# A change to a kernel

A Trainium2 kernel in raw Bass. Each change is traced through the code before it is run; then its result is given, and at the end why.

## The inputs

From the reference program:

~~~python
D_MODEL = 1024
BATCH = 1
SEQ = 512
DEPTH = 1
EPS = 1e-6
A_GROUPS = 8
A_GROUP_DIM = D_MODEL // A_GROUPS
A_WIDTH = A_GROUPS * A_GROUP_DIM
CHUNK = 128
B_HEADS = 8
B_HEAD_DIM = D_MODEL // 16
B_V_DIM = 2 * B_HEAD_DIM
QK_WIDTH = B_HEADS * 2 * B_HEAD_DIM
B_WIDTH = B_HEADS * B_V_DIM
Q_BLOCK = 128
IN_COLS = 2 * A_WIDTH + 2 * QK_WIDTH + B_WIDTH
N_GROUPS = 4
EXPERTS_PER_GROUP = 8
N_EXPERTS = N_GROUPS * EXPERTS_PER_GROUP
TOP_K = 2
D_EXPERT = D_MODEL // 4
MOE_BLOCK = 128
CHUNK_2 = 64
SB_BLOCK = 128
DN_HEADS = 4
DN_DK = 128
DN_DV = 128
DN_CONV = 4
SB_HEADS = 8
SB_DH = 64
DN_WIDTH = DN_HEADS * DN_DV
SB_WIDTH = SB_HEADS * SB_DH
N_BRANCH = 2
A_QKV1 = 2 * DN_HEADS * DN_DK + DN_WIDTH
A_Z1 = A_QKV1 + DN_WIDTH
A_B1 = A_Z1 + DN_HEADS
A_A1 = A_B1 + DN_HEADS
B_QKV1 = A_A1 + 3 * SB_WIDTH
B_Z1 = B_QKV1 + SB_WIDTH
G1 = B_Z1 + N_BRANCH * D_MODEL
PROJ_WIDTH = G1
_drawn_inputs = setup_inputs
def setup_inputs(seed=0):
    out = dict(first_inputs(seed))
    for name, value in second_inputs(seed + 1).items():
        if name != "x":
            out[name + "_2"] = value
    return out
def setup_inputs(seed=0):
    import zlib
    import numpy as np
    out = dict(_drawn_inputs(seed))
    spreads = {}
    factors = {'v_norm_g': 3.841,
     'b_s': 3.051,
     'q_norm_g': 4.395,
     'k_norm_g': 2.943,
     'lambda_k1': 5.281,
     'lambda_q2': 5.657,
     'sub_norm_g': 4.047,
     'b_gate': 3.865,
     'b_rg': 6.009,
     'b_re': 4.889,
     'norm_gain_2': 5.877,
     'b_gate_2': 8.0,
     'dn_out_gain_2': 8.0,
     'sb_q_gain_2': 8.0,
     'sb_k_gain_2': 8.0}
    for name, (base, spread) in spreads.items():
        noise = np.random.default_rng([zlib.crc32(name.encode()), seed]).standard_normal(out[name].shape)
        drawn = base * np.exp(spread * noise) if base else spread * noise
        out[name] = __import__('jax').numpy.asarray(drawn.astype(out[name].dtype))
    for name, factor in factors.items():
        out[name] = (out[name] * factor).astype(out[name].dtype)
    return out
~~~

## The kernel

This version passes the check below. Parts that the changes do not touch are left out, as marked.

~~~python
import collections
from contextlib import ExitStack
import concourse.bass as bass
import concourse.mybir as mybir
F32 = mybir.dt.float32
F32R = mybir.dt.float32r
I32 = mybir.dt.int32
U32 = mybir.dt.uint32
ALU = mybir.AluOpType
ACT = mybir.ActivationFunctionType
AX_X = mybir.AxisListType.X
MUL, ADD, SUB, MAX, MIN = ALU.mult, ALU.add, ALU.subtract, ALU.max, ALU.min
P = 128
BANKS = 8
BANK = 512
EPS = 1e-6
NEG = -1.0e30
class Signal:
    def __init__(self, sem, step=1):
        self.sem, self.step, self.count, self.at, self.counting = sem, step, 0, {}, True
    def mark(self, *event):
        self.count += self.step
        if event:
            assert self.counting or self.at[event] >= self.count, event
            if self.counting:
                self.at[event] = self.count
        return self.sem, self.step
    def also(self, *event):
        if self.counting:
            self.at[event] = self.count
    def now(self):
        return self.sem, self.count
    def __getitem__(self, event):
        event = event if isinstance(event, tuple) else (event,)
# ... lines 35 to 38 left out
    def wait_ge(self, sem, value):
        if value > self.past.get(sem.name, 0):
            self.past[sem.name] = value
            self.e.wait_ge(sem, value)
# ... lines 43 to 54 left out
class Banks:
    def __init__(self):
        self.of = {}
        self.begin()
    def begin(self):
        self.full, self.inside, self.before = collections.deque(range(BANKS)), [None] * BANKS, {}
    def take(self, key):
        b = self.full.popleft()
        self.before[key], self.inside[b], self.of[key] = self.inside[b], key, b
    def filled(self, key):
        self.full.append(self.of[key])
def build(nc, x, norm1_g, w_in, v_norm_g, w_s, b_s, q_norm_g, k_norm_g, lambda_q1, lambda_k1,
# ... lines 67 to 71 left out
    sb = lambda name, shape, dt=F32: ctx.enter_context(nc.sbuf_tensor(name, shape, dt))
    SEQ, D = x.shape[1], x.shape[2]
    NT = SEQ // P
    KD = D // P
    HB = 4
# ... lines 77 to 86 left out
    EXTRA = (SEQ * TOPK) // (CAP + 1)
# ... lines 88 to 90 left out
    DH, DK = a_log_2.shape[1], 128
# ... lines 92 to 94 left out
    LEVELS = 6
    NB = 2 * DH
    N16 = NT * DH
# ... lines 98 to 104 stand in the diff
    raw = sb("raw", [P, NR, UNIT])
    whi = sb("whi", [P, NS, UNIT], F32R)
    wlo = sb("wlo", [P, NS, UNIT], F32R)
    hthi = sb("hthi", [P, KD, SEQ], F32R)
    htlo = sb("htlo", [P, KD, SEQ], F32R)
    with nc.sbuf_tensor("y_plain", [P, 2, KD, SEQ], F32) as y_plain:
        pass
    yhi = sb("yhi", [P, KD, SEQ], F32R)
    ylo = sb("ylo", [P, KD, SEQ], F32R)
    m_all = sb("merged", [P, KD * SEQ])
    W = sb("work", [P, 4, UNIT])
    T = sb("scratch", [P, 5632])
# ... lines 117 to 122 left out
    PS = ctx.enter_context(nc.psum_tensor("PS", [P, BANKS, BANK], F32))
# ... lines 124 to 154 left out
    def column(name, ap, n):
        at = v_at[0]
# ... lines 157 to 159 left out
    for name, ap, n in (
# ... lines 161 to 167 left out
        at = column(name, ap, n)
        column_loads.append((vrows[at:at + n, :], ap))
    for name, g in (("q1", q_norm_g), ("k1", k_norm_g), ("q2", sb_q_gain_2), ("k2", sb_k_gain_2)):
        at = column(name, g, 1)
        for half in range(2):
            column_loads.append((vrows[at:at + 1, 64 * half:64 * half + 64], g))
    assert v_at[0] <= P
    g1, gv, bg, g2, g3, bg2 = (columns[n] for n in ("g1", "gv", "bg", "g2", "g3", "bg2"))
# ... lines 176 to 200 left out
    ba, dta = small(NT, NB), small(2 * DH)
# ... lines 202 to 209 left out
    xv = x.rearrange("b (i p) d -> p (b i) d", p=P)
    xs = W[:, 0:2, :].rearrange("p a n -> p (a n)").rearrange("p (i d) -> p i d", i=NT)
    xw = W[:, 2:4, :].rearrange("p a n -> p (a n)").rearrange("p (i d) -> p i d", i=NT)
# ... lines 213 to 219 stand in the diff
    def matrix(name, src, rows_, c0):
        unit[name] = len(units), rows_ // BANK
# ... lines 222 to 224 left out
    def expert_up(n):
        unit["up", n] = len(units), 2
        for kh in range(2):
            units.append([
                (lambda a, j=j: a.rearrange("p (j k f) -> p j k f", j=2, k=HB)[:, j],
                 w[0, n].rearrange("(p k) f -> p k f", k=KD)[:, HB * kh:HB * kh + HB, :])
# ... lines 231 to 243 left out
    for half in range(2):
# ... lines 245 to 292 left out
    def split_place(j):
# ... lines 294 to 296 left out
        if s == NS + 2:
            return tuple(a[:, HB:2 * HB, :].rearrange("p k n -> p (k n)") for a in (yhi, ylo))
        at = slice(HB * (s - NS), HB * (s - NS) + HB)
        return tuple(a[:, at, :].rearrange("p k n -> p (k n)") for a in (hthi, htlo))
# ... lines 301 to 317 stand in the diff
        return PS[:, bank.of[key] if not pe.counting else 0, :]
    def emptied(key):
        done = ("out", *(key or ()))
        return ve[done] if done in ve.at else ac[done] if done in ac.at else (pe.sem, 0)
# ... lines 322 to 328 left out
    dist, dist_i = T[:, 0:BANK], W[:, 3, 0:BANK].bitcast(I32)
# ... lines 330 to 334 left out
    qT = W[:, 1, :].rearrange("p (c n) -> p c n", c=HB)
    kT = W[:, 2, :].rearrange("p (c n) -> p c n", c=HB)
# ... lines 337 to 342 stand in the diff
    iot_i, toki = SI[:, 0:CAP], SI[:, 64:64 + NT]
    slot_i = SI[:, 72:72 + 2 * NT]
# ... lines 345 to 366 left out
    NAT = tiles(W[:, 0:3, :].rearrange("p a n -> p (a n)"))
# ... lines 368 to 370 left out
    bat = T[0:NB, 3584:3584 + SEQ]
# ... lines 372 to 375 left out
    places += [y_plain[:, a, n, :] for a in range(2) for n in range(KD)]
    places = [heads(a) for a in places]
    S, vn = places.pop(0), places.pop(0)
    sets = [places[12:24], places[0:12]]
# ... lines 380 to 386 stand in the diff
    sq_out = T[:, 0:UNIT]
    tmp2 = T[:, UNIT:UNIT + 2 * BANK].rearrange("p (u n) -> p u n", u=2)
# ... lines 389 to 393 left out
    widths = [SEQ - P * j for j in range(NT)]
    offs = [sum(widths[:j]) for j in range(NT)]
    SPW = sum(widths)
# ... lines 397 to 402 left out
    def tensor(e):
        on = Waits(e)
        def fresh(*key):
            bank.take(key)
            on.wait_ge(*emptied(bank.before[key]))
            return PS[:, bank.of[key], :]
# ... lines 409 to 411 left out
        def passes(o, lh, ll, rh, rl, start, stop):
            e.matmul(o, lh, rh, start=start, stop=False)
            e.matmul(o, lh, rl, start=False, stop=False)
            return e.matmul(o, ll, rh, start=False, stop=stop)
        def normalise(tag):
            on.wait_ge(*po["ident"])
            on.wait_ge(*ve[tag, "xs"])
            for k in range(KD):
                ps = fresh(tag, k)
# ... lines 421 to 423 left out
                bank.filled((tag, k))
                if tag == "n2" and k:
                    router(k - 1)
        def router(k):
            on.wait_ge(*wr_got["all"])
            on.wait_ge(*ve["out", "n2", k])
# ... lines 430 to 488 stand in the diff
            kt = n * HB
            for c in range(HB):
                cols = slice(c * P, c * P + P)
                ps = fresh(name, b, c)
                for kk in range(kt):
                    wh, wl = parts[kk // HB]
                    on.wait_ge(*ve["lo", j0 + kk // HB])
                    on.wait_ge(*ready)
                    m = passes(ps, hthi[:, kk, cols], htlo[:, kk, cols], wh[:, kk % HB, :], wl[:, kk % HB, :],
                               kk == 0, kk == kt - 1)
# ... lines 499 to 506 left out
        on.wait_ge(*vec_got["all"])
        on.wait_ge(*po["ident"])
        ps = fresh("vectors")
        e.transpose(ps[:, 0:P], vrows[:, :], ident).then_inc(*pe.mark("vectors"))
        bank.filled(("vectors",))
        normalise("n1")
        h_ready = ve["out", "n1", KD - 1]
# ... lines 514 to 549 left out
        def scores(b, n):
# ... lines 551 to 567 left out
        def times_v(b, n):
# ... lines 569 to 578 left out
            if i == NT - 1:
                bank.filled(("o", b, h))
        def finish(b, n):
# ... lines 582 to 584 left out
            ps = fresh("yb", b * 4 + h)
            on.wait_ge(*ve["out", "o", b, h])
            for i in range(NT):
# ... lines 588 to 600 stand in the diff
                on.wait_ge(*ve["lam"])
                e.matmul(ps[:, 0:1], ones[0:1, :], lam3[0:1, :], start=True, stop=True).then_inc(*pe.mark("nlam"))
                bank.filled(("nlam",))
                product("ua", 1, True, yhi, ylo, by_k=lambda k: ve["ya", k])
            product("k", half, False, hthi, htlo, h_ready)
            turn_block("q", half, W[:, 0, :], ve["q", half, "normed"])
# ... lines 607 to 612 stand in the diff
                next(beside, None)
                next(beside, None)
                if 0 <= n - 2 < STEPS:
                    turn_weights(half, n - 2)
# ... lines 617 to 629 stand in the diff
        normalise("n2")
        router(KD - 1)
        for i in range(NT):
            m = e.matmul(PS[0:NG + NE, bank.of["logits",], i * P:i * P + P], router_bias, ones[0:1, :], start=False,
                         stop=i == NT - 1)
        m.then_inc(*pe.mark("logits"))
        bank.filled(("logits",))
        ps = fresh("lg")
# ... lines 638 to 643 left out
        ps = fresh("rank")
        rp = ps[:, 0:(NT + 1) * NE].rearrange("p (i e) -> p i e", i=NT + 1)
        on.wait_ge(*ve["both"])
        on.wait_ge(*po["upper"])
# ... lines 648 to 653 left out
        ps = fresh("info")
# ... lines 655 to 675 left out
        def up(n):
            u, j0 = n % 2, unit["up", n][0]
            ps = fresh("up", n)
            for kh in range(2):
                j = j0 + kh
                wh, wl = (a.rearrange("p (j k f) -> p j k f", j=2, k=HB) for a in split_place(j))
                on.wait_ge(*ve["lo", j])
                on.wait_ge(*ve["tokens", n])
                for k in range(HB):
                    kk = kh * HB + k
# ... lines 686 to 690 left out
        def down(n):
            u, j = n % 2, unit["down", n][0]
            wh, wl = (a.rearrange("p (k n) -> p k n", k=2) for a in split_place(j))
            for half in range(2):
                bank.take(("down", n, half))
            for half in range(2):
                cols, key = slice(half * BANK, half * BANK + BANK), ("down", n, half)
# ... lines 698 to 722 left out
        with e.If(v):
            more = Waits(e)
            for j in range(EXTRA):
# ... lines 726 to 741 left out
                for half in range(2):
                    cols = slice(half * BANK, half * BANK + BANK)
# ... lines 744 to 748 left out
        h_ready = ve["out", "n3", KD - 1]
# ... lines 750 to 762 left out
        ps = fresh("ba")
# ... lines 764 to 768 left out
        ps = fresh("dta")
# ... lines 770 to 773 left out
        ps = fresh("bat")
# ... lines 775 to 781 left out
        ps = fresh("sums")
# ... lines 783 to 883 left out
        chains, beside = [chain(0), chain(1)], beside_steps()
# ... lines 885 to 889 left out
        for _ in beside:
# ... lines 891 to 899 left out
        def product_around(name, b, hi, lo, ready, early):
            j0, n = unit[name, b]
            for c in range(HB):
                bank.take((name, b, c))
            for kh in range(2):
                j = j0 + kh
                wh, wl = halves(j)
                for c in range(HB):
                    key = name, b, c
# ... lines 909 to 912 left out
                    for k in range(HB):
                        kk, cols = kh * HB + k, slice(c * P, c * P + P)
# ... lines 915 to 989 left out
    def vector(e):
        on = Waits(e)
        tt, ts, stt = e.tensor_tensor, e.tensor_scalar, e.scalar_tensor_tensor
# ... lines 993 to 998 left out
        def split():
            j = next_unit[0]
            next_unit[0] += 1
            hi, lo = split_place(j)
            on.wait_ge(*ac["hi", j])
            tt(lo, raw_place(j), as_f32(hi), SUB).then_inc(*ve.mark("lo", j))
# ... lines 1005 to 1009 left out
        def inverse_root(tag, n):
            v, _, y, h = (rms_tmp[:, i * 32:i * 32 + n] for i in range(4))
# ... lines 1012 to 1019 left out
        def normalise(tag, gains, before=()):
# ... lines 1021 to 1048 left out
        e.tensor_copy(vcols, inside("vectors")[:, 0:P]).then_inc(*ve.mark("out", "vectors"))
# ... lines 1050 to 1101 left out
            e.tensor_copy(dist, dist_i).then_inc(*ve.mark("dist"))
        def scores(b, n):
# ... lines 1104 to 1132 left out
        def normalise_head(b, n):
# ... lines 1134 to 1141 left out
            if b * 4 + h:
                on.wait_ge(*pe["yb", b * 4 + h - 1])
            tt(tiles(ON), tiles(inside("o", b, h)), bc(r, [P, NT, P]), MUL).then_inc(*ve.mark("out", "o", b, h))
        def finish(b, n):
            h, i = steps[n]
            if i < NT - 1:
                return
            hh = b * 4 + h
            on.wait_ge(*ac["yb hi", hh])
# ... lines 1151 to 1168 stand in the diff
                gains_and_distances()
                split()
                split()
            split()
            split()
            group_norm("k", half, f"k{half}", W[:, 3, :], SQ, HD)
# ... lines 1175 to 1180 stand in the diff
                next(beside, None)
                next(beside, None)
# ... lines 1183 to 1189 stand in the diff
                    finish(half, n - 5)
# ... lines 1191 to 1197 stand in the diff
            for b in range(2):
                for _ in range(halves):
                    split()
                for c in range(HB):
# ... lines 1202 to 1208 stand in the diff
                    tt(mg[:, k, :], mg[:, k, :], tmp, ADD).then_inc(*ve.mark(event, "sum", k))
                    if c:
# ... lines 1211 to 1221 stand in the diff
            split()
            for c in range(HB):
                cols = slice(b * BANK, b * BANK + BANK)
                on.wait_ge(*pe["wo", b, c])
                on.wait_ge(*xw_got["all"])
                tt(x1[:, c, cols], inside("wo", b, c), xw[:, c, cols], ADD).then_inc(*ve.mark("out", "wo", b, c))
# ... lines 1228 to 1234 left out
        on.wait_ge(*po["count"])
# ... lines 1236 to 1301 left out
        cur, step = 0, 1
        while step < NE:
# ... lines 1304 to 1306 left out
            cur, step = 1 - cur, 2 * step
# ... lines 1308 to 1350 left out
        for n in range(2):
            of = slice(n * NT, (n + 1) * NT)
# ... lines 1353 to 1392 left out
        for _ in range(LENT_SPLIT):
# ... lines 1394 to 1415 left out
        with e.If(v):
            more = Waits(e)
            for j in range(EXTRA):
# ... lines 1419 to 1430 left out
                for half in range(2):
                    cols = slice(half * BANK, half * BANK + BANK)
# ... lines 1433 to 1505 left out
        for n in range(2):
            part, tag = NAT[:, :, n * NH:(n + 1) * NH], f"len{n}"
# ... lines 1508 to 1635 left out
        chains, beside = [chain(0), chain(1)], beside_steps()
# ... lines 1637 to 1641 left out
        for _ in beside:
# ... lines 1643 to 1679 left out
        def stick_out(pair):
            on.wait_ge(*pe["yb2", pair])
            tt(OUT_, inside("yb2", pair), ZB[:, pair, :], MUL).then_inc(*ve.mark("out", "yb2", pair))
            on.wait_ge(*ac["yb2 hi", pair])
            tt(ylo[:, 4 + pair, :], OUT_, as_f32(yhi[:, 4 + pair, :]), SUB).then_inc(*ve.mark("yb2", pair))
# ... lines 1685 to 1696 left out
        for b in range(2):
            split()
            for c in range(HB):
# ... lines 1700 to 1702 left out
                tt(mg[:, k, :], inside("u2a", b, c), gate[:, k, :], MUL).then_inc(*ve.mark("out", "u2a", b, c))
        ve.also("first merged")
# ... lines 1705 to 1711 stand in the diff
                    split()
            for c in range(HB):
                cols = slice(b * BANK, b * BANK + BANK)
                on.wait_ge(*pe["out", b, c])
                on.wait_ge(*x2_got["all"])
                tt(xw[:, c, cols], inside("out", b, c), xw[:, c, cols], ADD).then_inc(*ve.mark("result", b, c))
                ve.also("out", "out", b, c)
    def scalar(e):
        on = Waits(e)
# ... lines 1721 to 1723 left out
        def act(o, i, f, bias=0.0, scale=1.0, accum_out=None):
            need = {ACT.Exp: "natural_log_exp_and_others", ACT.Ln: "natural_log_exp_and_others",
                    ACT.Sigmoid: "sigmoid_and_others"}.get(f)
            if need and need != table[0]:
                table[0] = need
                e.preload_act_table_set(need)
            if accum_out is None:
                return e.activation(o, i, f, bias=bias, scale=scale)
            return e.activation(o, i, f, bias=bias, scale=scale, accum_out=accum_out)
        def split():
            j = next_unit[0]
            next_unit[0] += 1
            hi, _ = split_place(j)
            on.wait_ge(*raw_got[raw_slot[j]][j])
            if split_prior[j] is not None:
                on.wait_ge(*pe["unit", split_prior[j]])
            if split_slot[j] >= NS and split_prior[j] is None:
                on.wait_ge(*pe["info"])
            act(hi, raw_place(j), ACT.Copy).then_inc(*ac.mark("hi", j))
        def root(tag, n):
            v, l, y, _ = (rms_tmp[:, i * 32:i * 32 + n] for i in range(4))
# ... lines 1745 to 1748 left out
        def normalise(tag, gains, ready, before=()):
# ... lines 1750 to 1816 left out
        def turn_weights(b, n):
# ... lines 1818 to 1822 left out
            act(AT[:, n % 2, 0:w], inside("weights", b, n)[:, 0:w], ACT.Copy).then_inc(
# ... lines 1824 to 1840 left out
        def finish(b, n):
            h, i = steps[n]
            if i < NT - 1:
                return
            hh = b * 4 + h
# ... lines 1846 to 1872 stand in the diff
            if half:
                free = [pe["yb", 3], ve["weights", 0, STEPS - 1], pe["times v", 0, STEPS - 1],
                        pe["weights", 0, STEPS - 1], ve["out", "yb", 3]]
            else:
# ... lines 1877 to 1882 stand in the diff
                    split()
                    for c in range(HB):
                        on.wait_ge(*pe["ua", b, c])
                        act(mg[:, b * HB + c, :], inside("ua", b, c), ACT.Copy).then_inc(*ac.mark("out", "ua", b, c))
# ... lines 1887 to 1889 left out
            natural_block("k", half, W[:, 3, :], SQ, [ve["q", half, "normed"], ve["dist"], po["dist"]])
            root(f"k{half}", 32)
            split()
            split()
# ... lines 1894 to 1899 stand in the diff
                if 0 <= n - 2 < STEPS:
                    turn_weights(half, n - 2)
# ... lines 1902 to 1908 stand in the diff
                    finish(half, n - 5)
# ... lines 1910 to 1921 stand in the diff
                    split()
                for c in range(HB):
                    k = b * HB + c
                    on.wait_ge(*ve[event, "sum", k])
                    on.wait_ge(*free)
                    act(hthi[:, k, :], mg[:, k, :], ACT.Copy).then_inc(*ac.mark(event, "hi", k))
        merge_second(2, "merged", pe["gb", 1, HB - 1])
# ... lines 1929 to 1936 left out
        def bring(n):
# ... lines 1938 to 1940 left out
            act(GHI[:, n % 2], HF, ACT.Copy).then_inc(*ac.mark("tokens hi", n))
        def hand_over(n):
            on.wait_ge(*pe["hidden", n])
            act(HHI[:, n % 2], inside("hidden", n)[:, 0:2 * CAP].rearrange("p (k n) -> p k n", k=2),
                ACT.Copy).then_inc(*ac.mark("hidden hi", n))
# ... lines 1946 to 1950 left out
        def down(n):
# ... lines 1952 to 1954 left out
            for half in range(2):
                cols = slice(half * BANK, half * BANK + BANK)
# ... lines 1957 to 1962 left out
        for _ in range(LENT_SPLIT):
# ... lines 1964 to 2038 left out
        act(ab, ab, ACT.Ln, bias=1.0).then_inc(*ac.mark())
# ... lines 2040 to 2098 left out
        def beside_steps():
            before = None
            for name in ("qb", "kb"):
                dst = tiles(beside_nat[name])
                for c in range(HB):
# ... lines 2104 to 2111 left out
                    before = "sums", name, c
# ... lines 2113 to 2122 left out
        chains, beside = [chain(0), chain(1)], beside_steps()
# ... lines 2124 to 2128 left out
        for _ in beside:
# ... lines 2130 to 2142 left out
        def stick_softplus(h, j):
# ... lines 2144 to 2151 left out
            act(l, l, ACT.Ln, bias=1.0).then_inc(*ac.mark("softplus", h, j))
# ... lines 2153 to 2161 left out
        for h in range(SBH + 1):
            for j in backward:
# ... lines 2164 to 2167 left out
                if j == NT - 2 and h and (h - 1) % 2:
# ... lines 2169 to 2172 left out
                    act(OUT_, inside("stick out", pair), ACT.Copy).then_inc(*ac.mark("out", "stick out", pair))
                if j == 0 and h and h % 2 == 0:
                    pair = (h - 1) // 2
                    on.wait_ge(*ve["out", "yb2", pair])
                    act(yhi[:, 4 + pair, :], OUT_, ACT.Copy).then_inc(*ac.mark("yb2 hi", pair))
        gates("g2a", bg2, 0, [pe["stick values", SBH - 1], pe["yb2", 3]])
# ... lines 2179 to 2185 stand in the diff
    def gpsimd(e):
        on = Waits(e)
        def settle():
            on.wait_ge(*po.now())
        e.memset(ident, 0.0).then_inc(*po.mark())
        settle()
        e.affine_select(out=ident, in_=ident, compare_op=ALU.not_equal, fill=1.0, base=0, pattern=[[-1, P]],
                        channel_multiplier=1).then_inc(*po.mark("ident"))
        settle()
        e.memset(ones, 1.0).then_inc(*po.mark("ones"))
        settle()
        e.affine_select(out=upper, in_=ones, compare_op=ALU.is_gt, fill=0.0, base=0, pattern=[[1, P]],
                        channel_multiplier=-1).then_inc(*po.mark("upper"))
        on.wait_ge(*ws_got["all"])
        e.affine_select(out=wsn, in_=wsn, compare_op=ALU.is_ge, fill=0.0, base=0, pattern=[[0, G_A], [-1, P]],
                        channel_multiplier=1).then_inc(*po.mark("spatial"))
        e.memset(zrows, 0.0).then_inc(*po.mark())
        settle()
        for n in range(8):
            e.dma_start(y_dram[NE * CAP:, :].rearrange("(n p) d -> n p d", n=8)[n], zrows).then_inc(*yz_put.mark())
        yz_put.also("all")
# ... lines 2207 to 2209 left out
        e.iota(dist_i, pattern=[[1, BANK]], base=-(SEQ - P), channel_multiplier=-1).then_inc(*po.mark("iota"))
        on.wait_ge(*ve["dist"])
        e.affine_select(out=dist, in_=dist, compare_op=ALU.is_ge, fill=NEG, base=SEQ - P, pattern=[[-1, BANK]],
# ... lines 2213 to 2222 stand in the diff
            on.wait_ge(*xn_put["all"])
            if n > 2:
                on.wait_ge(*pe["bring", n - 3])
            e.indirect_dma_start(out=XG[:, u, :], out_offset=None, in_=xn_dram,
                                 in_offset=bass.IndirectOffsetOnAxis(ap=idx[:, n:n + 1], axis=0)).then_inc(
                *xg_got[u].mark(n))
# ... lines 2229 to 2234 left out
        on.wait_ge(*pe["unit", TWO - 1])
        on.wait_ge(*yo_put[0][NE - 2])
        on.wait_ge(*yo_put[1][NE - 1])
        v = e.value_load(ov_ids[0:1, EXTRA:EXTRA + 1], min_val=0, max_val=EXTRA)
        with e.If(v):
            more = Waits(e)
            for j in range(EXTRA):
                if j:
                    more.wait_ge(*ov_y[j - 1])
                e.indirect_dma_start(out=oxg, out_offset=None, in_=xn_dram,
                                     in_offset=bass.IndirectOffsetOnAxis(ap=idx[:, NE + j:NE + j + 1], axis=0)
                                     ).then_inc(*ov_xg.mark(j))
            more.wait_ge(*ov_y[EXTRA - 1])
        for i in range(NT):
            for n in range(2):
                e.indirect_dma_start(out=YG[:, i, n, :], out_offset=None, in_=y_dram,
                                     in_offset=bass.IndirectOffsetOnAxis(ap=slot_u[:, n * NT + i:n * NT + i + 1],
                                                                         axis=0)).then_inc(*y_got[i].mark(n))
        on.wait_ge(*ve["out", "n3", KD - 1])
        ii, jj = T[:, 0:P].bitcast(I32), T[:, P:2 * P].bitcast(I32)
        e.iota(ii, pattern=[[1, P]], base=0, channel_multiplier=0).then_inc(*po.mark())
        e.iota(jj, pattern=[[0, P]], base=0, channel_multiplier=1).then_inc(*po.mark("distance"))
    def sync(e):
        on = Waits(e)
        def load(j):
            if raw_prior[j] is not None and raw_prior[j] < LATE <= j and raw_slot[j]:
                on.wait_ge(*pe["turned", "kb" if raw_slot[j] == 2 else "qb", 0, HB - 1])
            elif raw_prior[j] is not None:
                on.wait_ge(*ve["lo", raw_prior[j]])
# ... lines 2264 to 2266 left out
            for place, src in units[j]:
                e.dma_start(place(raw_place(j)), src).then_inc(*raw_got[raw_slot[j]].mark(j))
        for i in range(NT):
            e.dma_start(m_all[:, i * D:(i + 1) * D], xv[:, i, :]).then_inc(*x_got[i].mark(i))
        on.wait_ge(*ve["rows"])
        for place, src in column_loads + row_loads:
            e.dma_start(place, src).then_inc(*vec_got.mark())
        vec_got.also("all")
        e.dma_start(wba, W_IN2[:, B_A:B_A + NB].rearrange("(k p) n -> p k n", p=P)).then_inc(*ba_got.mark("all"))
        for j in range(NR + NS):
            load(j)
        e.dma_start(wsn, w_s[0].rearrange("g t s -> t g s")).then_inc(*ws_got.mark())
# ... lines 2279 to 2296 stand in the diff
        on.wait_ge(*ve["n2", "xs"])
        e.dma_start(xn_dram.rearrange("(i p) d -> p i d", p=P), xs).then_inc(*xn_put.mark("all"))
# ... lines 2299 to 2302 left out
        on.wait_ge(*pe["unit", TWO - 1])
        on.wait_ge(*yo_put[0][NE - 2])
        on.wait_ge(*yo_put[1][NE - 1])
        on.wait_ge(*yz_put["all"])
        v = e.value_load(ov_ids[0:1, EXTRA:EXTRA + 1], min_val=0, max_val=EXTRA)
        with e.If(v):
            more = Waits(e)
            for j in range(EXTRA):
# ... lines 2311 to 2317 left out
                more.wait_ge(*ov_ve["down", j, 1])
                e.dma_start(y_dram[(NE + j) * CAP:(NE + j + 1) * CAP, :], oxg).then_inc(*ov_y.mark(j))
            more.wait_ge(*ov_y[EXTRA - 1])
        on.wait_ge(*ve["x2", NT - 1])
# ... lines 2322 to 2330 left out
        for b in range(2):
            for c in range(HB):
                cols = slice(b * BANK, b * BANK + BANK)
# ... lines 2334 to 2342 left out
    with nc.Block() as block:
        @block.sync
        def _(e):
            sync(e)
        @block.tensor
        def _(e):
            tensor(e)
        @block.vector
        def _(e):
            vector(e)
        @block.scalar
        def _(e):
            scalar(e)
        @block.gpsimd
        def _(e):
# ... lines 2358 to 2364 left out
def kernel(**inputs):
# ... lines 2366 to 2370 left out
    for name in INPUTS:
        a = np.ascontiguousarray(inputs[name])
        arrays[f"in_{name}"] = a
        args.append(nc.dram_tensor(f"in_{name}", a.shape, mybir.dt.from_np(a.dtype),
                                   kind="ExternalInput").ap())
# ... lines 2376 to 2380 left out
~~~

## The check

Each version is built for the chip and then run in the instruction-level simulator with its race detector on. The run must end, and the outputs must be finite and agree with the reference within bounds. A version can fail by a data race, a semaphore race, a deadlock, NaN or inf, wrong values, a read of memory that it has not written, or a refusal by the build. The simulator fills memory that was never written with NaN and refuses most reads of bytes that still belong to an earlier tile.

## Change 1, to the kernel above

~~~diff
--- before.py
+++ after.py
@@ -98,7 +98,7 @@
     NH = DH * DK
     xn_dram = nc.dram_tensor("xn_scratch", [SEQ, D], F32, kind="Internal").ap()
     y_dram = nc.dram_tensor("y_scratch", [SLOTS, D], F32, kind="Internal").ap()
-    gate_dram = nc.dram_tensor("gate_scratch", [2, KD, P, SEQ], F32, kind="Internal").ap()
+    gate_dram = nc.dram_tensor("gate_scratch", [KD, P, SEQ], F32, kind="Internal").ap()
     x2_dram = nc.dram_tensor("x2_scratch", [SEQ, D], F32, kind="Internal").ap()
     NR, NS = 3, 2
     LENT_RAW, LENT_SPLIT = 2, 3
@@ -213,7 +213,8 @@
     x1 = m_all[:, :].rearrange("p (i d) -> p i d", i=NT)
     mg = m_all[:, :].rearrange("p (k n) -> p k n", k=KD)
     gate = W[:, 0:2, :].rearrange("p a n -> p (a n)").rearrange("p (k n) -> p k n", k=KD)
-    gate_a = W[:, 2:4, :].rearrange("p a n -> p (a n)").rearrange("p (k n) -> p k n", k=KD)
+    gate_a = [y_plain[:, k // HB, HB + k % HB, :] for k in range(KD)]
+    gate_b = W[:, 1:3, :].rearrange("p a n -> p (a n)").rearrange("p (k n) -> p k n", k=KD)
     h2t = W[:, 2:4, :].rearrange("p a n -> p (a n)").rearrange("p (k n) -> p k n", k=KD)
     merge_tmp = T[:, 4608:4608 + 2 * BANK].rearrange("p (a n) -> p a n", a=2)
     units, unit = [], {}
@@ -301,17 +302,18 @@
     pe, ve, ac, po = (Signal(sem(f"{n}_done")) for n in ("tensor", "vector", "scalar", "pool"))
     landing = lambda name: Signal(sem(f"{name}_landed"), 16)
     x_got = [landing(f"x_tile{i}") for i in range(NT)]
-    vec_got, ba_got, ws_got, yz_put, wr_got, gate_got, xw_got, xn_put, x2_put, x2_got, out_put = (
-        landing(n) for n in ("vectors", "ba", "spatial", "zeros", "router", "gate", "xw", "xn", "x2", "x2w", "out"))
+    vec_got, ba_got, ws_got, yz_put, wr_got, xw_got, xn_put, x2_put, x2_got, out_put = (
+        landing(n) for n in ("vectors", "ba", "spatial", "zeros", "router", "xw", "xn", "x2", "x2w", "out"))
     raw_got = [landing(f"raw{s}") for s in range(NR + LENT_RAW)]
     gate_put = [landing(f"gate_out{i}") for i in range(2)]
+    gate_got = [landing(f"gate_in{b}") for b in range(2)]
     xg_got = [landing(f"tokens{i}") for i in range(3)]
     yo_put = [landing(f"expert_out{i}") for i in range(2)]
     y_got = [landing(f"y_tile{i}") for i in range(NT)]
     ov_pe, ov_ve, ov_ac = (Signal(sem(f"over_{n}")) for n in ("tensor", "vector", "scalar"))
     ov_xg, ov_w, ov_y = (landing(f"over_{n}") for n in ("tokens", "weights", "rows"))
-    signals = [pe, ve, ac, po, *x_got, vec_got, ba_got, ws_got, yz_put, wr_got, gate_got, xw_got, xn_put, x2_put,
-               x2_got, out_put, *raw_got, *gate_put, *xg_got, *yo_put, *y_got, ov_pe, ov_ve, ov_ac, ov_xg, ov_w,
+    signals = [pe, ve, ac, po, *x_got, vec_got, ba_got, ws_got, yz_put, wr_got, xw_got, xn_put, x2_put,
+               x2_got, out_put, *raw_got, *gate_put, *gate_got, *xg_got, *yo_put, *y_got, ov_pe, ov_ve, ov_ac, ov_xg, ov_w,
                ov_y]
     bank = Banks()
     def inside(*key):
@@ -337,6 +339,9 @@
     vN = tiles(W[:, 0, :])
     steps = [(h, i) for h in range(4) for i in range(NT)]
     STEPS = len(steps)
+    AHEAD = 2
+    SPLITS = (18, 34, 50, 66)
+    GATED = 2 * KD * HB
     wr = T[:, 0:KD * (NG + NE)].rearrange("p (k n) -> p k n", k=KD)
     lgt = W[0:NG + NE, 3, 0:SEQ]
     lg = tmp_(NT, NG + NE)
@@ -380,7 +385,6 @@
     beside_sq = places[24].rearrange("p h n -> p (h n)")
     beside_nat = {"qb": raw[:, 1, :], "kb": raw[:, 2, :]}
     PAUSE = 5
-    GAP = 6
     spread = lambda a, i: bc(by_tile(a, i), [P, DH, DK])
     each = lambda a: a.unsqueeze(1).broadcast_to([P, DH, P])
     O = NAT[:, :, 2 * NH:3 * NH]
@@ -430,59 +434,42 @@
             e.matmul(PS[0:NG + NE, bank.of["logits",], :], wr[:, k, :], h2t[:, k, :], start=k == 0, stop=False)
         def halves(j):
             return (a.rearrange("p (k n) -> p k n", k=HB) for a in split_place(j))
-        def product(name, b, turned, hi, lo, ready=None, by_k=None):
+        def part(name, b, kh, turned, hi, lo, ready=None, by_k=None):
             j0, n = unit[name, b]
-            kt = n * HB
+            j, last = j0 + kh, kh == n - 1
+            wh, wl = halves(j)
             for c in range(HB):
-                bank.take((name, b, c))
-            for kh in range(n):
-                j = j0 + kh
-                wh, wl = halves(j)
-                for c in range(HB):
-                    cols, key = slice(c * P, c * P + P), (name, b, c)
-                    ps = PS[:, bank.of[key], :]
-                    for k in range(HB):
-                        kk = kh * HB + k
-                        if k == 0:
-                            on.wait_ge(*ve["lo", j])
-                            if ready:
-                                on.wait_ge(*ready)
-                            if kh == 0:
-                                on.wait_ge(*emptied(bank.before[key]))
-                        if by_k:
-                            on.wait_ge(*by_k(kk))
-                        if turned:
-                            m = passes(ps, wh[:, k, cols], wl[:, k, cols], hi[:, kk, :], lo[:, kk, :],
-                                       kk == 0, kk == kt - 1)
-                        else:
-                            m = passes(ps, hi[:, kk, cols], lo[:, kk, cols], wh[:, k, :], wl[:, k, :],
-                                       kk == 0, kk == kt - 1)
-                    if kh == n - 1:
+                cols, key = slice(c * P, c * P + P), (name, b, c)
+                if kh == 0:
+                    bank.take(key)
+                ps = PS[:, bank.of[key], :]
+                for k in range(HB):
+                    kk = kh * HB + k
+                    on.wait_ge(*ve["lo", j])
+                    if ready:
+                        on.wait_ge(*ready)
+                    if kh == 0 and k == 0:
+                        on.wait_ge(*emptied(bank.before[key]))
+                    if by_k:
+                        on.wait_ge(*by_k(kk))
+                    if turned:
+                        m = passes(ps, wh[:, k, cols], wl[:, k, cols], hi[:, kk, :], lo[:, kk, :],
+                                   kk == 0, kk == n * HB - 1)
+                    else:
+                        m = passes(ps, hi[:, kk, cols], lo[:, kk, cols], wh[:, k, :], wl[:, k, :],
+                                   kk == 0, kk == n * HB - 1)
+                    if k == HB - 1 and last:
                         m.then_inc(*pe.mark(*key))
                         bank.filled(key)
-                    elif c == HB - 1:
+                        if c == HB - 1:
+                            pe.also("unit", j)
+                    elif k == HB - 1 and c == HB - 1:
                         m.then_inc(*pe.mark("unit", j))
-            pe.also("unit", j)
-        def product_in_steps(name, b, ready):
-            j0, n = unit[name, b]
-            parts = [tuple(halves(j0 + kh)) for kh in range(n)]
-            kt = n * HB
-            for c in range(HB):
-                cols = slice(c * P, c * P + P)
-                ps = fresh(name, b, c)
-                for kk in range(kt):
-                    wh, wl = parts[kk // HB]
-                    on.wait_ge(*ve["lo", j0 + kk // HB])
-                    on.wait_ge(*ready)
-                    m = passes(ps, wh[:, kk % HB, cols], wl[:, kk % HB, cols], hthi[:, kk, :], htlo[:, kk, :],
-                               kk == 0, kk == kt - 1)
-                    if kk < kt - 1:
-                        yield
-                m.then_inc(*pe.mark(name, b, c))
-                bank.filled((name, b, c))
-                yield
-            for kh in range(n):
-                pe.also("unit", j0 + kh)
+                    yield
+        def product(name, b, turned, hi, lo, ready=None, by_k=None, first=0):
+            for kh in range(first, unit[name, b][1]):
+                for _ in part(name, b, kh, turned, hi, lo, ready, by_k):
+                    pass
         def natural_in_steps(name, b, ready):
             j0, n = unit[name, b]
             parts = [tuple(halves(j0 + kh)) for kh in range(n)]
@@ -588,13 +575,17 @@
                 m = turn(ps[:, i * P:i * P + P], ON[:, i * P:i * P + P])
             m.then_inc(*pe.mark("yb", b * 4 + h))
             bank.filled(("yb", b * 4 + h))
+        yb_ready = lambda k: ve["out", "yb", k]
         def beside_attention(half):
             for b in range(2):
-                yield from product_in_steps(("ga", "gb")[half], b, h_ready)
-                for _ in range(GAP):
-                    yield
+                for kh in range(2):
+                    yield from part(("ga", "gb")[half], b, kh, True, hthi, htlo, h_ready)
+            if half == 0:
+                yield from part("q", 1, 0, False, hthi, htlo, h_ready)
+            else:
+                yield from part("ub", 0, 0, True, yhi, ylo, by_k=yb_ready)
         for half in range(2):
-            product("q", half, False, hthi, htlo, h_ready)
+            product("q", half, False, hthi, htlo, h_ready, first=half)
             if half == 0:
                 product("ua", 0, True, yhi, ylo, by_k=lambda k: ve["ya", k])
                 ps = fresh("nlam")
@@ -607,6 +598,8 @@
             product("v", half, False, hthi, htlo, h_ready)
             turn_block("k", half, W[:, 3, :], ve["k", half, "normed"])
             beside = beside_attention(half)
+            for _ in range(AHEAD):
+                next(beside)
             for n in range(STEPS + 5):
                 if n < STEPS:
                     scores(half, n)
@@ -617,13 +610,14 @@
                 next(beside, None)
                 if 0 <= n - 3 < STEPS:
                     times_v(half, n - 3)
-                next(beside, None)
+                if n < STEPS:
+                    next(beside, None)
                 if 0 <= n - 5 < STEPS:
                     finish(half, n - 5)
             for _ in beside:
                 pass
         for b in range(2):
-            product("ub", b, True, yhi, ylo, by_k=lambda k: ve["out", "yb", k])
+            product("ub", b, True, yhi, ylo, by_k=yb_ready, first=1 - b)
         for b in range(2):
             product("wo", b, False, hthi, htlo, by_k=lambda k: ve["merged", k])
         fresh("logits")
@@ -1151,18 +1145,19 @@
             stt(ylo[:, hh, :], inside("yb", hh), sg8, as_f32(yhi[:, hh, :]), MUL, SUB).then_inc(
                 *ve.mark("out", "yb", hh))
         def beside_attention(half):
-            for b in range(2):
-                for c in range(HB):
-                    for kk in range(KD):
-                        yield
-                for step in range(GAP):
-                    if step in (0, 2):
-                        split()
-                    yield
+            for step in range(GATED + KD * 2):
+                if step in SPLITS:
+                    split()
+                yield
         for half in range(2):
             split()
             split()
             group_norm("q", half, f"q{half}", W[:, 0, :], SQ, HD)
+            if half:
+                for k in range(KD):
+                    on.wait_ge(*ac["gate a", k])
+                    tt(mg[:, k, :], mg[:, k, :], gate_a[k], MUL).then_inc(*ve.mark())
+                ve.also("first merged 1")
             if half == 0:
                 split()
                 split()
@@ -1175,6 +1170,8 @@
             split()
             split()
             beside = beside_attention(half)
+            for _ in range(AHEAD):
+                next(beside)
             for n in range(STEPS + 5):
                 if n < STEPS:
                     scores(half, n)
@@ -1183,7 +1180,8 @@
                 if 0 <= n - 3 < STEPS:
                     normalise_head(half, n - 3)
                 next(beside, None)
-                next(beside, None)
+                if n < STEPS:
+                    next(beside, None)
                 if 0 <= n - 1 < STEPS:
                     combine(half, n - 1)
                 if 0 <= n - 5 < STEPS:
@@ -1191,7 +1189,7 @@
             for _ in beside:
                 pass
         ve.also("attention")
-        def merge_second(name, halves, event):
+        def merge_second(name, halves, event, gate):
             def low_part(k):
                 on.wait_ge(*ac[event, "hi", k])
                 tt(htlo[:, k, :], mg[:, k, :], as_f32(hthi[:, k, :]), SUB).then_inc(*ve.mark(event, k))
@@ -1202,7 +1200,7 @@
                     k = b * HB + c
                     tmp = merge_tmp[:, k % 2, :]
                     on.wait_ge(*pe[name, b, c])
-                    on.wait_ge(*ac[event, "gate"])
+                    on.wait_ge(*ac[event, "gate", k])
                     settle()
                     tt(tmp, inside(name, b, c), gate[:, k, :], MUL).then_inc(*ve.mark("out", name, b, c))
                     settle()
@@ -1211,11 +1209,7 @@
                         low_part(k - 1)
                     if c == HB - 1:
                         low_part(k)
-        for k in range(KD):
-            on.wait_ge(*ac["gate a", k])
-            tt(mg[:, k, :], mg[:, k, :], gate_a[:, k, :], MUL).then_inc(*ve.mark())
-        ve.also("first merged 1")
-        merge_second("ub", 2, "merged")
+        merge_second("ub", 2, "merged", gate_b)
         ve.also("merge end")
         for b in range(2):
             split()
@@ -1705,7 +1699,7 @@
         for b in range(2):
             split()
             split()
-        merge_second("u2b", 1, "merged2")
+        merge_second("u2b", 1, "merged2", gate)
         for b in range(2):
             for _ in range(2):
                 if next_unit[0] < UNITS:
@@ -1846,27 +1840,29 @@
             on.wait_ge(*pe["yb", hh])
             on.wait_ge(*ve["gains"])
             on.wait_ge(*pe["ua", 1, HB - 1])
+            if b:
+                on.wait_ge(*ve["first merged 1"])
             act(yhi[:, hh, :], inside("yb", hh), ACT.Copy, scale=sg8).then_inc(*ac.mark("yb hi", hh))
-        def gate_chunk(half, b, c):
-            name, k = ("ga", "gb")[half], b * HB + c
+        def gate_chunk(half, k):
+            name, b, c = ("ga", "gb")[half], k // HB, k % HB
             on.wait_ge(*pe[name, b, c])
-            if half or k > 1:
-                on.wait_ge(*gate_put[k % 2][half * KD + k - 2])
+            if half == 0:
+                on.wait_ge(*pe["ua", 1, HB - 1])
+                act(gate_a[k], inside(name, b, c), ACT.Copy).then_inc(*ac.mark("out", name, b, c))
+                return
+            if k > 1:
+                on.wait_ge(*gate_put[k % 2][k - 2])
             else:
-                on.wait_ge(*ve["dist"])
                 on.wait_ge(*yz_put["all"])
             act(merge_tmp[:, k % 2, :], inside(name, b, c), ACT.Copy).then_inc(*ac.mark("out", name, b, c))
         def beside_attention(half):
-            for b in range(2):
-                for c in range(HB):
-                    for kk in range(KD - 1):
-                        yield
-                    gate_chunk(half, b, c)
-                    yield
-                for step in range(GAP):
-                    if step in (0, 2):
-                        split()
-                    yield
+            for step in range(GATED + KD * 2):
+                if step in SPLITS:
+                    split()
+                at = step % (KD * HB) - HB * HB
+                if step < GATED and at >= 0 and at % HB == HB - 1:
+                    gate_chunk(half, step // (KD * HB) * HB + at // HB)
+                yield
         for half in range(2):
             split()
             split()
@@ -1877,6 +1873,9 @@
                 free = [pe["z", G_A - 1], ve["out", "z", G_A - 1]]
             natural_block("q", half, W[:, 0, :], SQ, free)
             root(f"q{half}", 32)
+            if half:
+                for k in range(KD):
+                    act(gate_a[k], gate_a[k], ACT.Sigmoid, bias=bg[:, k:k + 1]).then_inc(*ac.mark("gate a", k))
             if half == 0:
                 for b in range(2):
                     split()
@@ -1894,6 +1893,8 @@
             turn_block("k", half, W[:, 2, :], columns["k1"], [])
             natural_block("v", half, W[:, 0, :], None, [pe["turned", "q", half, HB - 1]])
             beside = beside_attention(half)
+            for _ in range(AHEAD):
+                next(beside)
             for n in range(STEPS + 5):
                 next(beside, None)
                 next(beside, None)
@@ -1902,7 +1903,8 @@
                 next(beside, None)
                 if 0 <= n - 3 < STEPS:
                     normalise_head(half, n - 3)
-                next(beside, None)
+                if n < STEPS:
+                    next(beside, None)
                 if 0 <= n - 1 < STEPS:
                     exponentials(half, n - 1)
                 if 0 <= n - 5 < STEPS:
@@ -1910,12 +1912,10 @@
             for _ in beside:
                 pass
         ac.also("attention")
-        on.wait_ge(*gate_got["all"])
         for k in range(KD):
-            act(gate_a[:, k, :], gate_a[:, k, :], ACT.Sigmoid, bias=bg[:, k:k + 1]).then_inc(*ac.mark("gate a", k))
-        for k in range(KD):
-            act(gate[:, k, :], gate[:, k, :], ACT.Sigmoid, bias=bg[:, KD + k:KD + k + 1]).then_inc(*ac.mark())
-        ac.also("merged", "gate")
+            on.wait_ge(*gate_got[k // HB][k // HB])
+            act(gate_b[:, k, :], gate_b[:, k, :], ACT.Sigmoid, bias=bg[:, KD + k:KD + k + 1]).then_inc(
+                *ac.mark("merged", "gate", k))
         def merge_second(halves, event, free):
             for b in range(2):
                 for _ in range(halves):
@@ -2179,7 +2179,8 @@
         for b in range(2):
             split()
         gates("g2b", bg2, KD, [ve["first merged"]])
-        ac.also("merged2", "gate")
+        for k in range(KD):
+            ac.also("merged2", "gate", k)
         merge_second(1, "merged2", pe["g2b", 1, HB - 1])
         split()
         split()
@@ -2213,10 +2214,9 @@
                         channel_multiplier=1).then_inc(*po.mark("dist"))
         e.iota(iot_i, pattern=[[1, CAP]], base=0, channel_multiplier=0).then_inc(*po.mark("count"))
         e.iota(toki, pattern=[[P, NT]], base=0, channel_multiplier=1).then_inc(*po.mark("tokens"))
-        for half, name in enumerate(("ga", "gb")):
-            for k in range(KD):
-                on.wait_ge(*ac["out", name, k // HB, k % HB])
-                e.dma_start(gate_dram[half, k], merge_tmp[:, k % 2, :]).then_inc(*gate_put[k % 2].mark(half * KD + k))
+        for k in range(KD):
+            on.wait_ge(*ac["out", "gb", k // HB, k % HB])
+            e.dma_start(gate_dram[k], merge_tmp[:, k % 2, :]).then_inc(*gate_put[k % 2].mark(k))
         def gather(n):
             u = n % 3
             on.wait_ge(*ve["idx"])
@@ -2279,18 +2279,20 @@
         e.dma_start(bsrow, b_s[0:1].rearrange("o g t -> o (g t)")).then_inc(*ws_got.mark("all"))
         for j in range(NR + NS, unit["ub", 0][0] + NR):
             load(j)
+        on.wait_ge(*pe["scores", 1, STEPS - 1, 1])
+        for b in range(2):
+            on.wait_ge(*gate_put[0][HB * b + 2])
+            on.wait_ge(*gate_put[1][HB * b + 3])
+            e.dma_start(gate_b[:, HB * b:HB * b + HB, :], gate_dram[HB * b:HB * b + HB].rearrange(
+                "k p n -> p k n")).then_inc(*gate_got[b].mark(b))
         on.wait_ge(*ve["attention"])
         on.wait_ge(*pe["yb", 7])
         e.dma_start(wr[:, :, 0:NG], w_rg[0].rearrange("(k p) n -> p k n", p=P)).then_inc(*wr_got.mark())
         e.dma_start(wr[:, :, NG:], w_re[0].rearrange("(k p) n -> p k n", p=P)).then_inc(*wr_got.mark("all"))
-        on.wait_ge(*gate_put[0][2 * KD - 2])
-        on.wait_ge(*gate_put[1][2 * KD - 1])
-        e.dma_start(gate_a, gate_dram[0].rearrange("k p n -> p k n")).then_inc(*gate_got.mark("first"))
-        e.dma_start(gate, gate_dram[1].rearrange("k p n -> p k n")).then_inc(*gate_got.mark("all"))
         first_out = unit["wo", 0][0]
         for j in range(unit["ub", 0][0] + NR, first_out + NR):
             load(j)
-        on.wait_ge(*ve["first merged 1"])
+        on.wait_ge(*ve["merged", "sum", KD - 1])
         e.dma_start(xw, xv).then_inc(*xw_got.mark("all"))
         for j in range(first_out + NR, MOE + NS + NR):
             load(j)
~~~

### Trace

**Step 1. Inventory, in diff order.**
- `gate_dram` loses its half axis and becomes [KD, P, SEQ].
- `gate_a` moves to y_plain rows 4..7 of both planes (the bytes of `yhi`/`ylo`). `gate_b` is W[:,1:3].
- `gate_got` becomes two semaphores.
- AHEAD=2, SPLITS=(18,34,50,66) and GATED=64 are new; GAP is gone.
- Tensor: one generator `part` replaces two product bodies. Half of `q` 1 and of `ub` 0 moves into the attention loops.
- Vector: new split steps; the gate_a multiply moves to the start of half 1; `merge_second` takes a gate and waits per k.
- Scalar: ga chunks go to `gate_a`, gb chunks to `merge_tmp`; the sigmoids move; `finish` gains a wait.
- Pool stores gb only. Sync loads `gate_b` early and moves the `xw` wait.

**Step 2. Do the three generators count alike?**
`part` yields once per (c, k), 16 per part. Four gate parts give 64 and the extra part 16, total 80. Vector and scalar run `range(GATED + KD * 2)` = 64+16 = 80. Calls are 2 ahead, 16 trips of 4 and 5 trips of 3, so 81. The counts agree.

**Step 3. Is each unit split before use, into a free slot?**
`ga` 0 kh 0 ends at step 15, and step 18 splits `ga` 1 kh 0, used from 32. `ga` 0 kh 1 ends at 31; step 34 splits `ga` 1 kh 1, used from 48. Step 50 follows the end at 47 and splits `q` 1 kh 0, used from 64. Step 66 follows 63 and splits `q` 1 kh 1 for `product(..., first=half)`. Half 1 does the same with `gb` and `ub` 0. There are still four splits per half, and `first=1-b` gives `ub` 0 only kh 1 and `ub` 1 both. For the final kh, `pe.also("unit", j)` follows the last mark; for the earlier one `pe.mark("unit", j)` supplies it.

**Step 4. Do the banks run out or form a cycle?**
Gate parts hold four banks from kh 0 until kh 1 fills them. `o` holds one more, so three rotate through scores, weights and yb. `popleft` never meets an empty queue. With three rotating, scores(n) may need the bank of scores(n-1). Vector's `scores(n-1)` runs one trip earlier, but its body is left out. If only the scalar `exponentials(n-1)` emptied that bank, scalar would first wait on `turn_weights(n-2)`, behind PE's scores(n), and a cycle would result. Vector has its own `scores` at the head of the trip and `dist` is an additive mask, which points to the vector emptying it; the deciding lines are not printed. A weights bank is released by scalar `turn_weights`, an `o` bank by vector `normalise_head`, each in a position independent of later PE work.

Gate chunks: PE finishes b, c at step 32b+16+4c+3. Scalar fires when `at % HB == HB - 1` with k = 4b + at//4, the same step. For k=0 both are 19; for k=5 both are 55; for k=7 both are 63.

**Step 5. Is `gate_a` safe in yhi/ylo rows 4..7?**
The writer waits `pe["ua", 1, HB - 1]`, the last reader of those rows. Half 0 heads write rows 0..3. Half 1 heads write rows 4..7 only after `ve["first merged 1"]`, placed after all eight multiplies. Vector's ylo write waits `ac["yb hi", hh]`, behind the same wait. The early `ub` part reads rows 0..3 only.

**Step 6. Does scalar read its own `gate_a` without a wait?**
The copy and the in-place Sigmoid are both scalar, and queue order alone is not data visibility. In half 1, `free` holds `ve["out", "yb", 3]`. Vector marks it after `ac["yb hi", 3]`, issued at trip 20, whereas the last gate chunk is at trip 15. The wait therefore covers every chunk's completion count.
The multiply reads `mg`, written by "out ua" copies; `ac["gate a", k]` is a larger count on the same semaphore. The later sum of mg is behind `settle()`.

**Step 7. Is `merge_tmp` still protected?**
Removed with the old branch is `ve["dist"]`; scalar's `natural_block("k", ...)` lists that event, so half 1 is covered, and `yz_put` stays. For k>1, `gate_put[k % 2][k - 2]` guards reuse.
Vector overwrites tmp 0 at merge k=0. Could the store of k=6 still be reading it? `ac["merged","gate",0]` rests on `gate_got[0]`, hence stores 2 and 3, and on scalar's own waits before chunks 6 and 7, hence stores 4 and 5. That alone does not order it. However, vector first performs two splits, units ub0+2 and ub0+3. Sync issues `load(ub0+3)` in the range beginning `unit["ub", 0][0] + NR`, after waiting `gate_put[0][6]` and `gate_put[1][7]`. The split waits on `ac["hi", j]`, which waited for that load. Stores 6 and 7 are therefore finished.

**Step 8. The early loads into `gate_b`.**
b=0 writes W[:,1] (qT) and b=1 W[:,2] (kT). v stays in W[:,0]. Sync waits `pe["scores", 1, STEPS - 1, 1]`; the marking line is left out, as are any other attention scratch names. Printed users of those two slots are qT and kT.
DRAM rows 0..3 need stores 2 and 3 on top of 0 and 1; the k=2 store was issued only after store 0 had its full count, so 32 means both landed. Row 4 begins increments only after scalar has seen that 32, so no foreign increment meets the wait. The Trainium skill's DMA page requires the full completion count before a dependent DMA, and both reads wait for one. `gate_got` is one load per semaphore.
Does sync's wait starve anyone? Units through ub0+2 are already issued, and scores(1,15) needs none beyond.

**Step 9. `xw` into W[:,2:4].**
The new wait `ve["merged", "sum", KD - 1]` follows the last gate_b read. That sum needs wo units first_out and first_out+1, both loaded before the wait, so there is no cycle.

**Step 10. hthi and the second merge.**
The early `q` part reads hthi/htlo; overwriting waits `pe["gb", 1, HB - 1]`, later on PE. For merged2, scalar registers all eight gate events with `also` after `gates("g2b", ...)`, and W[:,0:2] is passed as before.

**Step 11. Legality.**
Scalar reads PSUM and writes fp32 SBUF, vector multiplies SBUF operands, and DMA stays between SBUF and DRAM. The PSUM page's rule for accumulation groups is respected: each interrupted group owns a whole bank, so no other `start` clears its bits.

**Step 12. Weighing.**
No printed line shows a fault. The riskiest new access is vector's merge write to `merge_tmp` against stores 6 and 7, closed by the split of ub0+3. The remaining doubt is the unseen emptying of score banks and unseen users of W[:,1:3]. The forecast is that the version will pass.

Verdict before the run: it passes the check (chance of passing: 84 in 100).

### Result

The version passed the check. It also gave the right result on a Trainium2 chip.

## Why change 1 passed

A near version failed with a data race:

~~~text
RaceCondition: Single-core race (core 0)
WRITE(scratch) without proper synchronization with prior op READ(scratch) that updates zeros_landed to 128, but this WRITE only waited on zeros_landed >= 0. The prior op is SDMA packets on SWDGE queue 0 (qPoolDynamic) engines 0,1,2,3,4,5,6,7,8,9,10,11,12,13,14 (#7 on engine 0).
Prior Instruction I-13206 :  PL DMACopy out=[dt.float32@y_scratch_set+2957312:[[1024, 120], [1, 1024]]] in=[dt.float32@scratch_set+4608:[[5632, 120], [1, 1024]]] queue=qPoolDynamic mode=Copy oob_is_err=True cce_op=AluOpType.bypass single_packet=False ant_dge_precooked=False  update:S[zeros_landed]+=16
[cut]
~~~

From that version to this one:

~~~diff
--- before.py
+++ after.py
@@ -1853,4 +1853,6 @@
             if k > 1:
                 on.wait_ge(*gate_put[k % 2][k - 2])
+            else:
+                on.wait_ge(*yz_put["all"])
             act(merge_tmp[:, k % 2, :], inside(name, b, c), ACT.Copy).then_inc(*ac.mark("out", name, b, c))
         def beside_attention(half):
~~~

The weak place is the first write of `merge_tmp`, which is `T[:, 4608:4608 + 2 * BANK]`. The message shows the zero-row stores reading `scratch_set+4608` with 1024 elements on 120 partitions, so both pieces of `merge_tmp` cover the bytes of `zrows`; its definition is not printed.

Pool issues eight such stores, each adding 16, and `yz_put["all"]` is 128. With `ga` now copied into `gate_a`, the first writers of `merge_tmp` are the `gb` chunks with k 0 and 1. They have no earlier gate store to wait for, and `else: on.wait_ge(*yz_put["all"])` orders them behind all eight reads. Later chunks wait for stores that depend on these.

The near version lacks that branch. Its message names the read that takes `zeros_landed` to 128 and a scratch write that waited only for 0. The write is likely the scalar copy for k 0 or 1. By then the stores have probably finished, yet no wait records it. The rule comes from the message: a write needs proper synchronization with the prior read of its bytes, here a wait covering the DMA's increment. The DMA page agrees that only the full count is a completion signal.

The trace in hindsight. The forecast was right. The near run turns on step 7, which says of the zero-row wait only that "`yz_put` stays". That is true, but it does not say that `zrows` shares the bytes or that k 0 and 1 have no other guard; step 12 ranked stores 6 and 7 as riskier. Recounted: 64+16 = 80 steps against 2+64+15 = 81 calls; chunks at 19, 55 and 63; last gate chunk in trip 15, last finish in trip 20; zero stores 8 × 16 = 128. Step 4 rested on the unseen emptying of score banks, and step 8 on the unseen scores mark and users of `W[:, 1:3]`. The pass settles both for the simulator, and the chip run gave the right result.

To carry over. When a change removes the early users of a shared scratch buffer, find the new first writer and check that it is still ordered, as by a wait for the full DMA count, its own or one that it depends on, after every DMA that read those bytes before, however long ago that read was issued.
